# A change to a kernel

A Trainium2 kernel in raw Bass for eight cores. Each change is traced through the code before it is run; then its result is given, and at the end why.

## The inputs

From the reference program:

~~~python
D_MODEL = 1024
BATCH = 1
SEQ = 512
DEPTH = 1
N_META = 16
D_RNN = D_MODEL
N_RNN_BLOCKS = 4
RNN_BLOCK = D_RNN // N_RNN_BLOCKS
CONV_WIDTH = 4
LRU_C = 8.0
POOL_WINDOWS = (2, 4, 8, 16)
N_POOL_GROUPS = len(POOL_WINDOWS)
D_POOL = D_MODEL // 2
POOL_GROUP = D_POOL // N_POOL_GROUPS
N_BRANCH = 2
D_IN_PROJ = 2 * D_RNN + D_POOL + N_BRANCH * D_MODEL
PEER_HEADS = 8
PEER_NKEYS = 128
N_EXPERTS = PEER_NKEYS * PEER_NKEYS
PEER_DK = 256
PEER_HALF = PEER_DK // 2
PEER_TOPK = 16
PEER_TOKENS_PER_STEP = 256
ALPHA = (2.0 * DEPTH) ** 0.25
BETA = (8.0 * DEPTH) ** -0.25
LN_EPS = 1e-5
kernel_name = "hybrid_rglru_pool_peer_deepnorm"
_drawn_inputs = setup_inputs
def setup_inputs(seed: int = 0) -> dict:
    key = jax.random.key(seed)
    ks = jax.random.split(key, 26)
    f32 = jnp.float32
    nrm = lambda k, shape, scale: jax.random.normal(k, shape, f32) * scale
    L = DEPTH
    u_a = jax.random.uniform(ks[11], (L, D_RNN), f32, minval=0.9, maxval=0.999)
    a_base = u_a ** (1.0 / LRU_C)
    return {
        "x": nrm(ks[0], (BATCH, SEQ, D_MODEL), 1.0),
        "meta": nrm(ks[1], (N_META, D_MODEL), 1.0),
        "ln_in_g": 1.0 + nrm(ks[2], (D_MODEL,), 0.02),
        "ln_in_b": nrm(ks[3], (D_MODEL,), 0.02),
        "w_in": nrm(ks[4], (L, D_MODEL, D_IN_PROJ), D_MODEL ** -0.5),
        "conv_w": nrm(ks[5], (L, CONV_WIDTH, D_RNN), CONV_WIDTH ** -0.5),
        "conv_b": nrm(ks[6], (L, D_RNN), 0.01),
        "w_rg": nrm(ks[7], (L, N_RNN_BLOCKS, RNN_BLOCK, RNN_BLOCK), RNN_BLOCK ** -0.5),
        "b_rg": nrm(ks[8], (L, N_RNN_BLOCKS, RNN_BLOCK), 0.01),
        "w_ig": nrm(ks[9], (L, N_RNN_BLOCKS, RNN_BLOCK, RNN_BLOCK), RNN_BLOCK ** -0.5),
        "b_ig": nrm(ks[10], (L, N_RNN_BLOCKS, RNN_BLOCK), 0.01),
        "lru_L": jnp.log(a_base) - jnp.log1p(-a_base),
        "w_proj_a": nrm(ks[12], (L, D_RNN, D_MODEL), D_RNN ** -0.5),
        "pool_w": nrm(ks[13], (L, N_POOL_GROUPS, POOL_GROUP, POOL_GROUP), POOL_GROUP ** -0.5),
        "pool_scale": 1.0 + nrm(ks[14], (L, D_POOL), 0.02),
        "w_proj_b": nrm(ks[15], (L, D_POOL, D_MODEL), D_POOL ** -0.5),
        "w_out": nrm(ks[16], (L, D_MODEL, D_MODEL), BETA * D_MODEL ** -0.5),
        "ln1_g": 1.0 + nrm(ks[17], (L, D_MODEL), 0.02),
        "ln1_b": nrm(ks[18], (L, D_MODEL), 0.02),
        "w_q": nrm(ks[19], (L, D_MODEL, PEER_HEADS * PEER_DK), D_MODEL ** -0.5),
        "sub_keys": nrm(ks[20], (L, PEER_HEADS, 2, PEER_NKEYS, PEER_HALF), PEER_HALF ** -0.5),
        "expert_u": nrm(ks[21], (L, N_EXPERTS, D_MODEL), D_MODEL ** -0.5),
        "expert_v": nrm(ks[22], (L, N_EXPERTS, D_MODEL), BETA),
        "ln2_g": 1.0 + nrm(ks[23], (L, D_MODEL), 0.02),
        "ln2_b": nrm(ks[24], (L, D_MODEL), 0.02),
    }
def setup_inputs(seed=0):
    import zlib
    import numpy as np
    out = dict(_drawn_inputs(seed))
    spreads = {}
    factors = {'b_rg': 46.517, 'b_ig': 35.107, 'pool_scale': 3.332, 'ln2_g': 8.487, 'ln2_b': 8.286}
    for name, (base, spread) in spreads.items():
        noise = np.random.default_rng([zlib.crc32(name.encode()), seed]).standard_normal(out[name].shape)
        drawn = base * np.exp(spread * noise) if base else spread * noise
        out[name] = __import__('jax').numpy.asarray(drawn.astype(out[name].dtype))
    for name, factor in factors.items():
        out[name] = (out[name] * factor).astype(out[name].dtype)
    return out
~~~

## The kernel

This version passes the check below. Parts that the changes do not touch are left out, as marked.

~~~python
from contextlib import ExitStack
# ... lines 2 to 8 stand in the diff
AX_X = mybir.AxisListType.X
CORES = 8
P = 128
D = 1024
HD = D // 2
META = 16
N = 512
OWN = N // CORES
SEQ = META + N
C = D // P
# ... lines 19 to 21 left out
PW = OWN + 16
HEADS = 8
KEYS = 128
# ... lines 25 to 28 left out
EPS = 1e-5
LRU_C = 8.0
NEG = -3.0e38
# ... lines 32 to 51 stand in the diff
    return [(kind, k) for kind, ends in (("gla", GLA_FILL), ("glb", GLB_FILL))
            for k in range(ends[fill - 1] if fill else 0, ends[fill])]
STREAM = ([("gr", 0), ("gr", 1), ("rnn", 0), ("gr", 2), ("rnn", 1)] + [("gr", k) for k in range(3, C)]
          + logits(0) + logits(1) + [("rnn", m) for m in range(2, 5)] + [("xp", k) for k in range(C // 2)] + logits(2)
          + [("rnn", m) for m in range(5, 8)] + logits(3) + [("rnn", m) for m in range(8, 11)] + logits(4)
          + [("rnn", 11)]
          + [("yb", k) for k in range(POOL_GROUPS)] + [("ya", k) for k in range(C)]
          + [(f"q{n}", k) for n in range(len(PIECES)) for k in range(len(PIECES[n]) * C // 2)])
# ... lines 60 to 66 stand in the diff
class Steps:
    def __init__(self, eng, sem):
        self.eng, self.sem, self.n = eng, sem, 0
    def done(self, ins):
        ins.then_inc(self.sem, 1)
        self.n += 1
    def wait(self):
        self.eng.wait_ge(self.sem, self.n)
def layer(nc, xs_d, ln_d, par_d, ident_d, pair_d, sel_d, iota_d, poolw_d, wgr_d, wgl_d, wxp_d, wrnn_d,
# ... lines 76 to 82 left out
    def place(name, shape, dt, cursor=top):
        t = nc.alloc_sbuf_tensor_at(name, shape, dt, offset=cursor[0])
        cursor[0] += size(shape)
        assert cursor[0] <= nc.sbuf_usable_end, (name, cursor[0] - nc.sbuf_usable_end)
        return t
    ring = place("ring", [P, RING, D], F32)
# ... lines 89 to 96 left out
    stats = place("stats", [P, NT, 12], F32)
    mv = place("mv", [P, NT, 2], F32)
    veps = place("veps", [P, NT], F32)
    sdev = place("sdev", [P, NT], F32)
    rstd = place("rstd", [P, NT], F32)
# ... lines 102 to 108 stand in the diff
    yat = place("yat", [P, C, OWN], F32)
    tha = place("tha", [P, HD], F32)
    thb = place("thb", [P, HD], F32)
    xp = thb
    poolw = place("poolw", [P, POOL_GROUPS, P], F32)
    poolt = place("poolt", [P, POOL_GROUPS, OWN], F32)
# ... lines 115 to 153 stand in the diff
    h1t = place("h1t", [P, HD], F32, r)
    q = place("q", [P, D], F32, r)
    qt = place("qt", [P, D], F32, r)
    final = place("final", [P, HD], F32, r)
# ... lines 158 to 172 left out
    ce = place("ce", [P, ROUNDS, TOPK], F32, r)
    wsum = place("wsum", [P, ROUNDS, 2], F32, r)
    wts = place("wts", [P, SLOTS], F32, r)
# ... lines 176 to 185 stand in the diff
            return ctx.enter_context(nc.semaphore(name))
        ring_in = [sem(f"ring_in{s}") for s in range(RING)]
        x_in = [sem(f"x_in{k}") for k in range(NT)]
        lnh_in, keys_in, wo_in, ident_in, par_in, const_in, pool_in = (
            sem(s) for s in ("lnh_in", "keys_in", "wo_in", "ident_in", "par_in", "const_in", "pool_in"))
# ... lines 191 to 212 stand in the diff
        h1t_done, h1t_act, h1t_dve, q_done, q_ready, qt_done, qt_ready, s_ready = (
            sem(s) for s in ("h1t_done", "h1t_act", "h1t_dve", "q_done", "q_ready", "qt_done", "qt_ready", "s_ready"))
        idx_ready, ce_ready, cexp_done = sem("idx_ready"), sem("ce_ready"), sem("cexp_done")
        uv_in = [sem(f"uv_in{s}") for s in range(BUFS)]
        last_v_in = sem("last_v_in")
        z_ready, gz_ready, diag_ready, v_used = (
            sem(s) for s in ("z_ready", "gz_ready", "diag_ready", "v_used"))
        out_ready, out_stored = sem("out_ready"), sem("out_stored")
        X_BANK, RI_BANK = (0, 1), (2, 3, 4)
        TR_BANK = ((6, 7), (2, 3), (4, 5), (2, 3), (4, 5))
        GR_BANK, GELT_BANK, GLA_BANK, GLB_BANK = 7, (7, 5), 6, 7
        XP_BANK, POOLT_BANK, MIXT_BANK, YB_BANK, YA_BANK, O_BANK = 5, 5, 5, 5, 4, 3
        MGT_BANK, PST_BANK, H1T_BANK = (0, 1), (1, 2), (2, 0)
        Q_BANK, QT_BANK, S_BANK, F_BANK = (3, 0, 2), (4, 1, 3), (5, 6, 4), 7
        QUARTERS = HD // 2
        def ring_slot(name):
            return POS[name] % RING
        def ring_full(name):
            return ring_in[ring_slot(name)], 16 * (POS[name] // RING + 1)
        def multiplied(kind):
            return used, max(CONSUMED[name] for name in STREAM if name[0] == kind)
        def rnn_multiplied(m):
            kind, k = RNN[m]
            return (x_done, X_AT[(k, 1)] + 1) if kind == "x" else (ri_done, 8 * k + 8)
        block = ctx.enter_context(nc.Block())
        @block.sync
        def _(sp):
            def source(name):
                kind, k = name
                rows = slice(k * P, (k + 1) * P)
                if kind == "rnn":
# ... lines 244 to 246 left out
                if kind[0] == "q":
                    return wq_d[k + sum(len(rounds) * C // 2 for rounds in PIECES[:int(kind[1])])]
                if kind in ("gla", "glb"):
                    return wgl_d["gla glb".split().index(kind), rows]
                return {"gr": wgr_d, "ya": wpa_d, "yb": wpb_d}[kind][rows]
            def stream(names):
                for name in names:
# ... lines 254 to 260 stand in the diff
                sp.dma_start(tile_rows(k), xs_d[row:row + rows, :]).then_inc(x_in[k], 16)
            for k in range(3):
                rows_in(k)
            stream(STREAM[:6])
            rows_in(3)
            stream(STREAM[6:7])
            rows_in(4)
            stream(STREAM[7:POS[("xp", 0)]])
            sp.dma_start(poolw[:, :, :], poolw_d).then_inc(pool_in, 16)
            for constant, source_d in ((pair, pair_d), (sel2, sel_d), (iota, iota_d)):
                sp.dma_start(constant[:, :], source_d).then_inc(const_in, 16)
            stream(STREAM[POS[("xp", 0)]:])
            sp.wait_ge(out_ready, 2)
            sp.dma_start(out_d.rearrange("t (h d) -> h t d", h=2), final[:, :]).then_inc(out_stored, 16)
            sp.wait_ge(out_stored, 16)
# ... lines 276 to 301 stand in the diff
                for half in range(2):
                    G.dma_start(h1dup[copy * OWN:(copy + 1) * OWN, half * HD:(half + 1) * HD],
                                h1[half * OWN:(half + 1) * OWN, :]).then_inc(h1dup_in, 16)
            for j in range(SLOTS):
# ... lines 306 to 311 left out
                if j < SLOTS - 1:
                    G.indirect_dma_start(uv[:, j % BUFS, :], None, uv_d,
                                         bass.IndirectOffsetOnAxis(ap=idx[:, j:j + 1], axis=0))\
                        .then_inc(uv_in[j % BUFS], 16)
                else:
                    rows = uv_d.rearrange("e (h d) -> (e h) d", h=2)
                    for half, arrived in enumerate((uv_in[j % BUFS], last_v_in)):
                        G.indirect_dma_start(uv[:, j % BUFS, half * D:(half + 1) * D], None, rows,
                                             bass.IndirectOffsetOnAxis(ap=last_idx[:, half:half + 1], axis=0))\
                            .then_inc(arrived, 16)
# ... lines 322 to 331 stand in the diff
                              tile[:, half * HD:(half + 1) * HD], start=start, stop=stop)
                return last
            def own_product(kind, ks, bank, stationary, total):
                for k in ks:
                    pe.wait_ge(*ring_full((kind, k)))
                    halves(bank, stationary(k), ring[:, ring_slot((kind, k)), :], k == 0, k == total - 1)\
                        .then_inc(used, 1)
            def own_rows(k):
                return ht32[:, k, PW - OWN:PW]
# ... lines 341 to 343 left out
            def row_transposes(t):
                pe.wait_ge(h_ready, t + 1)
                if t >= 3:
                    pe.wait_ge(rows_act, t - 1)
                    pe.wait_ge(rows_dve, t - 1)
                rows = TILES[t][1]
                per = C // len(TR_BANK[t])
                for b, bank in enumerate(TR_BANK[t]):
                    for k in range(per):
                        c = b * per + k
                        w = 512 // per
                        last = nc.tensor.transpose(ps[:, bank, k * w:k * w + rows],
                                                   tile_rows(t)[:, c * P:(c + 1) * P], ident[0:rows, 0:rows])
                    last.then_inc(tr_done, 1)
            def square_transposes(banks, src, done, at=0, squares=HD // P, per_bank=2, ready=None, first=None):
                for b in range(0, squares, per_bank):
                    if ready is not None:
                        pe.wait_ge(ready, b // per_bank + 1)
                    for j in range(b, min(b + per_bank, squares)):
                        out = ps[:, banks[j // per_bank], j % per_bank * P:(j % per_bank + 1) * P]
                        cols = slice(at + j * P, at + (j + 1) * P)
                        if first is None:
                            last = nc.tensor.transpose(out, src[:, cols], ident[:, :])
                        else:
                            mm(out, first[:, cols], ident[:, :], start=True, stop=False)
                            last = mm(out, src[:, cols], ident[:, :], start=False, stop=True)
                    last.then_inc(done, 1)
            def keep_warm(times, bank):
                for _ in range(times):
# ... lines 373 to 397 stand in the diff
                        if u >= len(RI_BANK):
                            pe.wait_ge(ri_evac, u - len(RI_BANK) + 1)
# ... lines 400 to 409 stand in the diff
            row_transposes(OWN_TILE)
            row_transposes(1)
            pe.wait_ge(rows_act, OWN_TILE + 1)
            pe.wait_ge(rows_dve, OWN_TILE + 1)
# ... lines 414 to 420 stand in the diff
            row_transposes(3)
            x_unit(1, 0)
# ... lines 423 to 429 stand in the diff
            square_transposes(GELT_BANK, gr, gelt_done)
            logits_of(1)
            x_chunk(2)
# ... lines 433 to 435 left out
            for k in range(C):
                name = ("xp", k // 2)
                if k % 2 == 0:
                    pe.wait_ge(*ring_full(name))
                for g in range(POOL_GROUPS):
                    if k == 0:
                        pe.wait_ge(pooled_ready, g + 1)
                    col = (k % 2) * HD + g * P
                    last = mm(ps[g % 2 * OWN:(g % 2 + 1) * OWN, XP_BANK, g // 2 * P:(g // 2 + 1) * P], pooled[g][:, k, :],
                              ring[:, ring_slot(name), col:col + P], start=k == 0 and g < 2, stop=k == C - 1 and g >= 2)
                if k % 2 == 1:
                    last.then_inc(used, 1)
# ... lines 448 to 455 left out
            for g in range(POOL_GROUPS):
                last = mm(ps[:, MIXT_BANK, g * OWN:(g + 1) * OWN], poolw[:, g, :], poolt[:, g, :],
                          start=True, stop=True)
            last.then_inc(mixt_done, 1)
# ... lines 460 to 469 left out
            for k in range(C):
                half = k // (C // 2)
                mm(ps[half * OWN:(half + 1) * OWN, O_BANK, (k % 4) * P:(k % 4 + 1) * P],
                   own_rows(k), alpha_ident[:, :], start=k % 4 == 0, stop=False)
            for c in range(C):
                pe.wait_ge(ya_ready, c + 1)
                own_product("ya", range(c, c + 1), YA_BANK, lambda k: yat[:, k, :], C)
            square_transposes(MGT_BANK, tha, mgt_done, ready=mrg_ready, first=thb)
            def chunk_of(t):
                def rows(k):
                    at = (k % 4) * P + (k // 4) * OWN
# ... lines 481 to 486 left out
            for k in range(C):
                last = halves(O_BANK, merged_rows(k), wo[:, k, :], False, k == C - 1)
            last.then_inc(o_done, 1)
# ... lines 490 to 492 left out
            mm(ps[:, PST_BANK[0], 0:2], pair[:, :], nstat[:, 0, 0:2], start=True, stop=True).then_inc(pst_done, 1)
# ... lines 494 to 499 left out
            for n, rounds in enumerate(PIECES):
                width, at = HEAD_COLS * len(rounds), HEAD_COLS * rounds[0]
                for k in range(C):
                    per = 2 // len(rounds)
                    name = (f"q{n}", k // per)
                    if k % per == 0:
                        pe.wait_ge(*ring_full(name))
                    for half in range(2):
                        col = (k % per) * 2 * width + half * width
                        last = mm(ps[half * OWN:(half + 1) * OWN, Q_BANK[n], 0:width], h1_rows(k),
                                  ring[:, ring_slot(name), col:col + width], start=k == 0, stop=k == C - 1)
                    if k % per == per - 1:
                        last.then_inc(used, 1)
                pe.wait_ge(q_ready, n + 1)
                square_transposes((QT_BANK[n],), q, qt_done, at, 2 * len(rounds), 4)
                pe.wait_ge(qt_ready, n + 1)
                pe.wait_ge(keys_in, 16)
                for i, rd in enumerate(rounds):
                    for p in range(2):
                        for half in range(2):
                            key = (4 * half + 2 * (rd % 2) + p) * KEYS
                            query = (2 * rd + p) * P + half * OWN
                            last = mm(ps[half * OWN:(half + 1) * OWN, S_BANK[n], (2 * i + p) * KEYS:(2 * i + p + 1) * KEYS],
                                      qt[:, query:query + OWN], keys[:, rd // 2, key:key + KEYS], start=True, stop=True)
                last.then_inc(s_ready, 1)
            mm(ps[:, F_BANK, :], alpha_ident[:, :], h1[:, :], start=True, stop=False)
            for j in range(SLOTS):
# ... lines 527 to 529 left out
                halves(F_BANK, diag[:, j % 2, :], uv[:, j % BUFS, D:2 * D], False, j == SLOTS - 1).then_inc(v_used, 1)
# ... lines 531 to 533 left out
            mm(ps[:, PST_BANK[1], 0:2], pair[:, :], nstat[:, 1, 0:2], start=True, stop=True).then_inc(pst_done, 1)
        @block.scalar
        def _(act):
            S_ = nc.scalar
            ch = Steps(act, act_step)
            S_.dma_start(ident[:, :], ident_d).then_inc(ident_in, 16)
            S_.dma_start(par[:, :], par_d).then_inc(par_in, 16)
            def deviation(t):
                rows = TILES[t][1]
                act.wait_ge(var_ready, t + 1)
# ... lines 544 to 563 stand in the diff
                if c >= 2:
                    act.wait_ge(conv_done, c - 1)
                S_.activation(xrp[:, c % 2, CONV - 1 + cols.start:CONV - 1 + cols.stop],
                              ps[:, X_BANK[u % 2], 0:cols.stop - cols.start], ACT.Copy).then_inc(x_evac, 1)
            act.wait_ge(one_ready, 1)
            ch.done(S_.activation(lam[:, 11, 1:2], lam[:, 11, 0:1], ACT.Sqrt))
            act.wait_ge(par_in, 16)
            deviation(OWN_TILE)
            deviation(1)
# ... lines 573 to 606 stand in the diff
                        act.wait_ge(ri_done, u + 1)
                        b = (o // 2) * C + 2 * n + o % 2
                        cols = SPAN[half]
                        S_.activation((RT, IT)[o // 2][:, (2 * n + o % 2) % 4, cols],
                                      ps[:, RI_BANK[u % len(RI_BANK)], 0:cols.stop - cols.start], ACT.Tanh,
                                      bias=halfb[:, b:b + 1], scale=0.5).then_inc(ri_evac, 1)
            def decayed(c):
                act.wait_ge(ri_evac, 8 * (c // 2) + 2 * (c % 2) + 2)
                if c >= 4:
                    act.wait_ge(ya_ready, c - 3)
                four = lam[:, 9, c:c + 1]
                ch.done(S_.activation(A[:, c % 4, :], RT[:, c % 4, :], ACT.Exp, bias=four, scale=four))
            def decay_tanh(c):
                minus = lam[:, 10, c:c + 1]
                ch.done(S_.activation(M[:, c % 4, :], RT[:, c % 4, :], ACT.Tanh, bias=minus, scale=minus))
            def squared_decay(c):
                eight, rt = lam[:, 8, c:c + 1], RT[:, c % 4, :]
                ch.wait()
                S_.activation(rt, rt, ACT.Exp, bias=eight, scale=eight).then_inc(a2_done, 1)
# ... lines 626 to 629 left out
            def multiplier(c):
                act.wait_ge(mm_done, c + 1)
                S_.activation(M[:, c % 4, :], M[:, c % 4, :], ACT.Sqrt).then_inc(mult_done, 1)
            def mixed_out():
                act.wait_ge(mixt_done, 1)
                for g in range(POOL_GROUPS):
                    S_.activation(mixt[:, g, :], ps[:, MIXT_BANK, g * OWN:(g + 1) * OWN], ACT.Copy,
                                  scale=par[:, PSC + g:PSC + g + 1]).then_inc(mixt_ready, 1)
            x_out(0, 1)
            x_out(1, 1)
            for b, bank in enumerate(GELT_BANK):
                act.wait_ge(gelt_done, b + 1)
# ... lines 642 to 656 stand in the diff
            decay(1)
            act.wait_ge(poolt_done, 1)
            S_.activation(poolt[:, :, :].rearrange("p g t -> p (g t)"), ps[:, POOLT_BANK, 0:POOL_GROUPS * OWN],
                          ACT.Copy).then_inc(poolt_ready, 1)
            for c in (4, 5):
# ... lines 662 to 669 stand in the diff
            for c in range(4):
                multiplier(c)
            x_out(6, 0)
# ... lines 673 to 682 stand in the diff
            gates_out(3, (0, 1))
            decayed(6)
            gates_out(3, (2,))
# ... lines 686 to 692 left out
            S_.activation(tha[:, :], ps[:, GLA_BANK, :], ACT.Tanh, scale=0.5).then_inc(th_ready, 1)
            act.wait_ge(*multiplied("glb"))
            S_.activation(thb[:, :], ps[:, GLB_BANK, :], ACT.Tanh, scale=0.5).then_inc(th_ready, 1)
            act.wait_ge(mgt_done, 1)
            S_.activation(mgt[:, 0:QUARTERS], ps[:, MGT_BANK[0], 0:QUARTERS], ACT.Copy, scale=0.5).then_inc(mgt_act, 1)
            def half_deviation(n):
                act.wait_ge(nvar_ready, n + 1)
                S_.activation(nstat[:, n, 7:8], nstat[:, n, 6:7], ACT.Sqrt).then_inc(nsd_ready, 1)
            half_deviation(0)
            act.wait_ge(h1t_done, 1)
            S_.activation(h1t[:, 0:QUARTERS], ps[:, H1T_BANK[0], 0:QUARTERS], ACT.Copy).then_inc(h1t_act, 1)
            for n, rounds in enumerate(PIECES):
                cols = slice(HEAD_COLS * rounds[0], HEAD_COLS * (rounds[-1] + 1))
                width = cols.stop - cols.start
                act.wait_ge(*multiplied(f"q{n}"))
                S_.activation(q[:, cols], ps[:, Q_BANK[n], 0:width], ACT.Copy).then_inc(q_ready, 1)
                act.wait_ge(qt_done, n + 1)
                S_.activation(qt[:, cols], ps[:, QT_BANK[n], 0:width], ACT.Copy).then_inc(qt_ready, 1)
            def weights_exp(rd):
                act.wait_ge(ce_ready, rd + 1)
                S_.activation(ce[:, rd, :], ce[:, rd, :], ACT.Exp).then_inc(cexp_done, 1)
            weights_exp(0)
            for j in range(SLOTS):
# ... lines 716 to 718 left out
                S_.activation(gz[:, j:j + 1], z[:, j:j + 1], ACT.Gelu_apprx_tanh).then_inc(gz_ready, 1)
            half_deviation(1)
        @block.vector
        def _(dve):
# ... lines 723 to 725 left out
            ch.done(V.memset(xrp[:, :, 0:CONV - 1], 0.0))
            ch.wait()
            def row_stats(t):
                rows = TILES[t][1]
                dve.wait_ge(x_in[t], 16)
                for h in range(2):
                    ch.done(V.bn_stats(stats[0:rows, t, 6 * h:6 * h + 6], tile_rows(t)[:, h * HD:(h + 1) * HD]))
# ... lines 733 to 735 left out
                V.tensor_scalar(veps[0:rows, t:t + 1], mv[0:rows, t, 1:2], EPS, None, ALU.add).then_inc(var_ready, 1)
            def row_norm(t):
                rows, row = TILES[t][1], tile_rows(t)
                dve.wait_ge(sd_ready, t + 1)
                ch.done(V.reciprocal(rstd[0:rows, t:t + 1], sdev[0:rows, t:t + 1]))
# ... lines 741 to 753 stand in the diff
                for c in range(C // 2, C):
                    ins = V.tensor_scalar(transposed_rows(t)[:, c, :],
                                          ps[:, TR_BANK[t][1], (c - C // 2) * P:(c - C // 2) * P + rows],
                                          par[:, GIN + c:GIN + c + 1], par[:, BIN + c:BIN + c + 1], ALU.mult, ALU.add)
                ins.then_inc(rows_dve, 1)
            row_stats(OWN_TILE)
            row_stats(1)
            row_norm(OWN_TILE)
            row_norm(1)
            dve.wait_ge(par_in, 16)
            transposed(OWN_TILE)
# ... lines 765 to 785 stand in the diff
                ch.done(V.tensor_tensor(total[:, :, window - 1:], before[:, :, window - 1:],
                                        before[:, :, window - 1 - back:PW - back], ALU.add))
                ch.wait()
                V.scalar_tensor_tensor(pooled[g][:, :, :], total[:, :, PW - OWN:], 1.0 / window, own, ALU.mult,
                                       ALU.subtract).then_inc(pooled_ready, 1)
                before = total
            def lru_constants():
                dve.wait_ge(lam_e, 1)
                e, s, z2, p = lam[:, 1, :], lam[:, 3, :], lam[:, 4, :], lam[:, 5, :]
                ch.done(V.tensor_scalar(lam[:, 2, :], e, 2.0, None, ALU.add))
                ch.done(V.tensor_scalar(halfb[:, :], par[:, BR:BR + 2 * C], 0.5, None, ALU.mult))
# ... lines 797 to 799 left out
                ch.done(V.tensor_tensor(s, s, e, ALU.mult))
                ch.wait()
                ch.done(V.tensor_tensor(z2, s, s, ALU.mult))
                ch.wait()
                ch.done(V.tensor_scalar(p, z2, 1.0 / 17.0, None, ALU.mult))
                for k in (15, 13, 11, 9, 7, 5, 3):
                    ch.wait()
                    ch.done(V.scalar_tensor_tensor(p, p, 1.0 / k, z2, ALU.add, ALU.mult))
                ch.wait()
                ch.done(V.scalar_tensor_tensor(p, p, 1.0, s, ALU.add, ALU.mult))
                ch.done(V.tensor_scalar(lam[:, 6, :], par[:, LL:LL + C], 0.0, LRU_C, ALU.min, ALU.mult))
                ch.wait()
                ch.done(V.scalar_tensor_tensor(lam[:, 8, :], p, -2.0 * LRU_C, lam[:, 6, :], ALU.mult, ALU.add))
                ch.wait()
                ch.done(V.tensor_scalar(lam[:, 9, :], lam[:, 8, :], 0.5, None, ALU.mult))
                ch.done(V.tensor_scalar(lam[:, 10, :], lam[:, 8, :], -0.5, None, ALU.mult))
                ch.wait()
                dve.sem_inc(lam_ready, 1)
# ... lines 818 to 824 stand in the diff
                w = [par[:, CW + CONV * c + k:CW + CONV * c + k + 1] for k in range(CONV)]
                ch.done(V.tensor_scalar(y, x[:, CONV - 1:], w[CONV - 1], par[:, CB + c:CB + c + 1],
                                        ALU.mult, ALU.add))
                for k in range(CONV - 2, -1, -1):
                    ch.wait()
                    ins = V.scalar_tensor_tensor(y, x[:, k:k + SEQ], w[k], y, ALU.mult, ALU.add)
                    if k:
# ... lines 832 to 845 stand in the diff
                starts = A[:, c % 4, 0:N].rearrange("p (m t) -> p m t", t=OWN)[:, 1:1 + RESETS, 0:1]
                ch.done(V.tensor_tensor(starts, starts, cut.unsqueeze(2), ALU.mult))
                V.scalar_tensor_tensor(M[:, c % 4, :], RT[:, c % 4, :], 1.0, M[:, c % 4, :], ALU.add, ALU.mult)\
                    .then_inc(mm_done, 1)
# ... lines 850 to 861 stand in the diff
                V.scalar_tensor_tensor(yat[:, c, :], M[:, c % 4, SEQ - OWN:SEQ], 0.5, gelt[:, at:at + OWN], ALU.mult,
                                       ALU.mult)\
                    .then_inc(ya_ready, 1)
# ... lines 865 to 880 stand in the diff
            recurrence(1)
# ... lines 882 to 889 stand in the diff
                    gated_input(c)
                for c in (2 * n, 2 * n + 1):
# ... lines 892 to 896 left out
            ch.done(V.scalar_tensor_tensor(thb[:, :], thb[:, :], 1.0, ps[:, YB_BANK, :], ALU.add, ALU.mult))
            dve.wait_ge(*multiplied("ya"))
            for half in range(2):
                cols = slice(half * QUARTERS, (half + 1) * QUARTERS)
                V.scalar_tensor_tensor(tha[:, cols], tha[:, cols], 1.0, ps[:, YA_BANK, cols], ALU.add, ALU.mult)\
                    .then_inc(mrg_ready, 1)
            dve.wait_ge(mgt_done, 2)
            V.tensor_scalar(mgt[:, QUARTERS:], ps[:, MGT_BANK[1], 0:QUARTERS], 0.5, None, ALU.mult).then_inc(mgt_dve, 1)
            def half_norm(n, row, bank, ready):
                st = nstat[:, n, :]
                ch.done(V.bn_stats(stats[:, n, 0:6], ps[:, bank, :]))
# ... lines 908 to 910 left out
                ch.done(V.tensor_copy(st[:, 2:4], ps[:, PST_BANK[n], 0:2]))
                ch.wait()
                ch.done(V.tensor_tensor(st[:, 4:5], st[:, 0:1], st[:, 2:3], ALU.subtract))
                ch.done(V.tensor_scalar(st[:, 5:6], st[:, 3:4], EPS, None, ALU.add))
                ch.wait()
                V.scalar_tensor_tensor(st[:, 6:7], st[:, 4:5], st[:, 4:5], st[:, 5:6], ALU.mult, ALU.add)\
                    .then_inc(nvar_ready, 1)
                dve.wait_ge(lnh_in, 32)
                ch.done(V.scalar_tensor_tensor(row, ps[:, bank, :], st[:, 2:3], lnh[:, n, 0, :],
                                               ALU.subtract, ALU.mult))
# ... lines 921 to 923 left out
                for half in range(2):
                    cols = slice(half * QUARTERS, (half + 1) * QUARTERS)
                    V.scalar_tensor_tensor(row[:, cols], row[:, cols], st[:, 8:9], lnh[:, n, 1, cols],
                                           ALU.mult, ALU.add).then_inc(ready, 1)
# ... lines 928 to 930 left out
            V.tensor_copy(h1t[:, QUARTERS:], ps[:, H1T_BANK[1], 0:QUARTERS]).then_inc(h1t_dve, 1)
            def decode(rd, at, bits):
# ... lines 933 to 960 left out
                V.scalar_tensor_tensor(idx[:, rd * TOPK + at + skip:rd * TOPK + at + 8], kk[:, 0, skip:], float(KEYS),
                                       kk[:, 1, skip:], ALU.mult, ALU.add).then_inc(idx_ready, 1)
# ... lines 963 to 966 left out
            def retrieve(rd):
                n = [rd in rounds for rounds in PIECES].index(True)
                at = 2 * (rd - PIECES[n][0])
# ... lines 970 to 1006 left out
                V.tensor_scalar(ce[:, rd, :], cv[:, :], cv[:, 0:1], None, ALU.subtract).then_inc(ce_ready, 1)
# ... lines 1008 to 1095 left out
    for core in range(CORES):
        rows = META + OWN * (core + 1)
# ... lines 1098 to 1111 left out
~~~

## The check

Each version is built for the chip and then run in the instruction-level simulator with its race detector on. The run must end, and the outputs must be finite and agree with the reference within bounds. A version can fail by a data race, a semaphore race, a deadlock, NaN or inf, wrong values, a read of memory that it has not written, or a refusal by the build. The simulator fills memory that was never written with NaN and refuses most reads of bytes that still belong to an earlier tile. The race detector takes semaphore waits and drains, with what follows from them, as order. Queue order serves between TensorE's matmuls and transposes, except in the row-tile case below; on another engine it does not order a compute instruction's write after an earlier compute instruction's read, whatever the distance. It also counts as data races, when nothing orders them, two engines on one PSUM bank and 32-partition quadrant, reads included; two matmuls from different row tiles of one tiling mode into one bank and quadrant; and two Pool instructions in which different Q7 cores both read or both write the same 16 partitions, the cores being counted from each operand's start partition. A wait on an engine's compute instruction covers its earlier compute instructions. Most reads of SBUF or PSUM bytes last written under another tensor's name are refused, padding included.

## Change 1, to the kernel above

~~~diff
--- before.py
+++ after.py
@@ -2,7 +2,6 @@
 import concourse.bass as bass
 from concourse import mybir
 F32 = mybir.dt.float32
-F32R = mybir.dt.float32r
 U32 = mybir.dt.uint32
 ALU = mybir.AluOpType
 ACT = mybir.ActivationFunctionType
@@ -32,20 +31,19 @@
 TILES = ((SEQ - OWN, OWN), (0, P), (P, P), (2 * P, P), (3 * P, SEQ - OWN - 3 * P))
 NT = len(TILES)
 OWN_TILE = 0
-SPLIT_ORDER = (1, 2, 0, 3, 4)
 SPAN = (slice(0, 2 * P), slice(2 * P, SEQ))
 X_UNITS = [(0, 0), (1, 0), (0, 1), (1, 1)] + [(c, half) for c in range(2, C) for half in range(2)]
 X_AT = {unit: u for u, unit in enumerate(X_UNITS)}
 CW, CB, BR, BI, LL, PSC, GIN, BIN, MASK = 0, 32, 40, 48, 56, 64, 68, 76, 84
 RESETS = N // OWN - 1
 NPAR = MASK + RESETS
-RING = 16
+RING = 18
 BUFS = 8
 PIECES = ((0,), (1,), (2, 3))
 HEAD_COLS = 2 * P
 GLA_FILL = (2, 3, 5, C, C)
 GLB_FILL = (0, 0, 0, 4, C)
-POOL_PRODUCTS = (6, 7)
+WO_AFTER = 12
 RETRIEVE_AT = {6 + TOPK * rd: rd + 1 for rd in range(ROUNDS - 1)}
 WARM = (16, 8, 16, 3, 8)
 def logits(fill):
@@ -60,7 +58,7 @@
 POS = {name: i for i, name in enumerate(STREAM)}
 CONSUMED = {}
 for _name in STREAM:
-    CONSUMED[_name] = 1 + sum((other[0] == "rnn") == (_name[0] == "rnn") for other in STREAM[:POS[_name]])
+    CONSUMED[_name] = 1 + sum(other[0] != "rnn" for other in STREAM[:POS[_name]])
 RNN = [("x", 0), ("x", 1), ("x", 2), ("x", 3), ("g", 0), ("x", 4), ("x", 5), ("g", 1), ("x", 6), ("x", 7),
        ("g", 2), ("g", 3)]
 RNN_AT = {name: m for m, name in enumerate(RNN)}
@@ -102,7 +100,6 @@
     nstat = place("nstat", [P, 2, 10], F32)
     h1 = place("h1", [P, HD], F32)
     htown = place("htown", [P, D], F32)
-    ht32 = place("ht32", [P, C, PW], F32)
     gr = place("gr", [P, HD], F32)
     gelt = gr
     mgt = gr
@@ -115,39 +112,33 @@
     mixt = place("mixt", [P, POOL_GROUPS, OWN], F32)
     region = top[0]
     r = [region]
-    ht_hi = place("ht_hi", [P, C, SEQ], F32R, r)
-    ht_lo = place("ht_lo", [P, C, SEQ], F32R, r)
-    whi = place("whi", [P, 2, D], F32R, r)
-    wlo = place("wlo", [P, 2, D], F32R, r)
+    ht = place("ht", [P, C, SEQ], F32, r)
+    ht32 = ht[:, :, SEQ - PW:SEQ]
     xrp = place("xrp", [P, 2, CONV - 1 + SEQ], F32, r)
-    xc_hi = place("xc_hi", [P, 4, SEQ], F32R, r)
-    xc_lo = place("xc_lo", [P, 4, SEQ], F32R, r)
     at_x = [r[0]]
-    X = place("X", [P, C, SEQ], F32, r)
-    at_a = r[0]
+    X = place("X", [P, 4, SEQ], F32, r)
     A = place("A", [P, 4, SEQ], F32, r)
-    at_m = [r[0]]
+    at_m = r[0]
     M = place("M", [P, 4, SEQ], F32, r)
     at_late = [r[0] + 2 * SEQ * 4]
     RT = place("RT", [P, 4, SEQ], F32, r)
     at_later = [r[0] + 2 * SEQ * 4]
     IT = place("IT", [P, 4, SEQ], F32, r)
+    wo = place("wo", [P, C, D], F32, r)
+    at_end = r[0]
+    lnh = place("lnh", [P, 2, 2, HD], F32, r)
+    keys = place("keys", [P, 2, D], F32, r)
     pooled = [place(f"pooled{g}", [P, C, OWN], F32, (at_late, at_later)[g // 2]) for g in range(POOL_GROUPS)]
-    sums = place("sums", [P, 2, C, PW], F32, [at_a])
+    sums = place("sums", [P, 2, C, PW], F32, [at_m])
     assert 2 * C * PW <= 4 * SEQ and 2 * C * OWN <= 2 * SEQ
     htok = place("htok", [P, NT - 1, D], F32, at_x)
+    assert at_x[0] <= at_m
     def tile_rows(t):
         rows = TILES[t][1]
         return htown[0:rows, :] if t == OWN_TILE else htok[0:rows, t - 1, :]
-    h32 = place("h32", [P, 2, C, P], F32, at_m)
-    assert at_x[0] <= at_a and at_m[0] <= at_a + 8 * SEQ * 4
     def transposed_rows(t):
-        rows = TILES[t][1]
-        return ht32[:, :, PW - OWN:PW] if t == OWN_TILE else h32[:, (t - 1) % 2, :, 0:rows]
-    r = [region]
-    wo = place("wo", [P, C, D], F32, r)
-    assert r[0] <= region + 2 * C * SEQ * 4
-    r_after_wo = r
+        row, rows = TILES[t]
+        return ht[:, :, row:row + rows]
     r = [region]
     h1dup = place("h1dup", [P, D], F32, r)
     junk = place("junk", [P, D], F32, r)
@@ -176,10 +167,8 @@
     z = place("z", [P, SLOTS], F32, r)
     gz = place("gz", [P, SLOTS], F32, r)
     diag = place("diag", [P, 2, OWN], F32, r)
-    r = [max(r[0], r_after_wo[0])]
-    lnh = place("lnh", [P, 2, 2, HD], F32, r)
-    keys = place("keys", [P, 2, D], F32, r)
     uv = place("uv", [P, BUFS, 2 * D], F32, r)
+    assert r[0] <= at_end
     with ExitStack() as ctx:
         ps = ctx.enter_context(nc.psum_tensor("ps", [P, 8, 512], F32))
         def sem(name):
@@ -191,22 +180,18 @@
         o_done, h1dup_in = sem("o_done"), sem("h1dup_in")
         alpha_ready = sem("alpha_ready")
         used = sem("used")
-        rnn_hi, rnn_split = sem("rnn_hi"), sem("rnn_split")
         dve_step, act_step = sem("dve_step"), sem("act_step")
         one_ready = sem("one_ready")
         var_ready, sd_ready, h_ready = sem("var_ready"), sem("sd_ready"), sem("h_ready")
-        tr_done, rows_act, rows_dve, ht_hi_done, ht_split = (
-            sem(s) for s in ("tr_done", "rows_act", "rows_dve", "ht_hi_done", "ht_split"))
+        tr_done, rows_act, rows_dve = (sem(s) for s in ("tr_done", "rows_act", "rows_dve"))
         gr_ready, gelt_done, gelt_ready, th_ready = (
             sem(s) for s in ("gr_ready", "gelt_done", "gelt_ready", "th_ready"))
         lam_e, lam_ready = sem("lam_e"), sem("lam_ready")
-        x_done, x_evac, conv_done, xc_hi_done, xc_split = (
-            sem(s) for s in ("x_done", "x_evac", "conv_done", "xc_hi_done", "xc_split"))
+        x_done, x_evac, conv_done = (sem(s) for s in ("x_done", "x_evac", "conv_done"))
         ri_done, ri_evac, gi_done, a2_done, mm_done, mult_done, ya_ready = (
             sem(s) for s in ("ri_done", "ri_evac", "gi_done", "a2_done", "mm_done", "mult_done", "ya_ready"))
         pooled_ready, xp_ready, poolt_done, poolt_ready, mixt_done, mixt_ready = (
             sem(s) for s in ("pooled_ready", "xp_ready", "poolt_done", "poolt_ready", "mixt_done", "mixt_ready"))
-        b_ready = sem("b_ready")
         mrg_ready, mgt_done, mgt_act, mgt_dve = (sem(s) for s in ("mrg_ready", "mgt_done", "mgt_act", "mgt_dve"))
         pst_ready, pst_done, nvar_ready, nsd_ready, h1_ready = (
             sem(s) for s in ("pst_ready", "pst_done", "nvar_ready", "nsd_ready", "h1_ready"))
@@ -254,7 +239,10 @@
                     i = POS[name]
                     if i >= RING:
                         last = STREAM[i - RING]
-                        sp.wait_ge(rnn_split if last[0] == "rnn" else used, CONSUMED[last])
+                        if last[0] == "rnn":
+                            sp.wait_ge(*rnn_multiplied(last[1]))
+                        else:
+                            sp.wait_ge(used, CONSUMED[last])
                     sp.dma_start(ring[:, i % RING, :], source(name)).then_inc(ring_in[i % RING], 16)
             def rows_in(k):
                 row, rows = TILES[k]
@@ -276,26 +264,12 @@
         @block.gpsimd
         def _(pool):
             G = nc.gpsimd
-            for m in range(len(RNN)):
-                raw = ring[:, ring_slot(("rnn", m)), :]
-                pool.wait_ge(*ring_full(("rnn", m)))
-                if m >= 2:
-                    pool.wait_ge(*rnn_multiplied(m - 2))
-                G.tensor_scalar(whi[:, m % 2, :], raw, 1.0, 0.0, ALU.mult, ALU.add).then_inc(rnn_hi, 1)
-                pool.wait_ge(rnn_hi, m + 1)
-                G.tensor_tensor(wlo[:, m % 2, :], raw, whi[:, m % 2, :].bitcast(F32), ALU.subtract)\
-                    .then_inc(rnn_split, 1)
-            pool.wait_ge(x_done, len(X_UNITS))
+            pool.wait_ge(x_done, WO_AFTER)
             for k in range(C):
                 G.dma_start(wo[:, k, :], wo_d[k * P:(k + 1) * P, :]).then_inc(wo_in, 16)
-            pool.wait_ge(*rnn_multiplied(len(RNN) - 1))
             for half in range(2):
                 G.dma_start(lnh[half * OWN:(half + 1) * OWN, :, :, :].rearrange("p n k d -> p (n k d)"),
                             ln_d[half:half + 1, :].partition_broadcast(OWN)).then_inc(lnh_in, 16)
-            for c in POOL_PRODUCTS:
-                pool.wait_ge(mult_done, c + 1)
-                pool.wait_ge(gi_done, c + 1)
-                G.tensor_tensor(X[:, c, :], X[:, c, :], M[:, c % 4, :], ALU.mult).then_inc(b_ready, 1)
             G.dma_start(keys[:, :, :], keys_d).then_inc(keys_in, 16)
             pool.wait_ge(h1_ready, 2)
             for copy in range(2):
@@ -322,10 +296,6 @@
         @block.tensor
         def _(pe):
             mm = nc.tensor.matmul
-            def three(out, lhi, llo, rhi, rlo, start, stop):
-                mm(out, lhi, rhi, start=start, stop=False)
-                mm(out, lhi, rlo, start=False, stop=False)
-                return mm(out, llo, rhi, start=False, stop=stop)
             def halves(bank, stationary, tile, start, stop):
                 for half in range(2):
                     last = mm(ps[half * OWN:(half + 1) * OWN, bank, :], stationary,
@@ -373,25 +343,23 @@
                     nc.tensor.transpose(ps[:, bank, 0:P], ident[:, :], ident[:, :])
             def x_unit(c, half):
                 u, m = X_AT[(c, half)], RNN_AT[("x", c)]
-                pe.wait_ge(rnn_split, m + 1)
+                pe.wait_ge(*ring_full(("rnn", m)))
                 if u >= 2:
                     pe.wait_ge(x_evac, u - 1)
                 cols = SPAN[half]
                 out = ps[:, X_BANK[u % 2], 0:cols.stop - cols.start]
+                tile = ring[:, ring_slot(("rnn", m)), :]
                 for k in range(C):
-                    if u == 0 and k == C // 2:
-                        pe.wait_ge(ht_split, 4)
-                    w = slice(k * P, (k + 1) * P)
-                    last = three(out, whi[:, m % 2, w], wlo[:, m % 2, w], ht_hi[:, k, cols], ht_lo[:, k, cols],
-                                 k == 0, k == C - 1)
+                    last = mm(out, tile[:, k * P:(k + 1) * P], ht[:, k, cols], start=k == 0, stop=k == C - 1)
                 last.then_inc(x_done, 1)
             def x_chunk(c):
                 x_unit(c, 0)
                 x_unit(c, 1)
             def gates_of(n):
                 m = RNN_AT[("g", n)]
-                pe.wait_ge(rnn_split, m + 1)
-                pe.wait_ge(xc_split, 2 * n + 2)
+                pe.wait_ge(*ring_full(("rnn", m)))
+                pe.wait_ge(conv_done, 2 * n + 2)
+                tile = ring[:, ring_slot(("rnn", m)), :]
                 for o in range(4):
                     for half in range(2):
                         u = 8 * n + 2 * o + half
@@ -400,10 +368,8 @@
                         cols = SPAN[half]
                         for kc in range(2):
                             at = (o // 2) * 512 + kc * 256 + (o % 2) * P
-                            x = (2 * n + kc) % 4
-                            last = three(ps[:, RI_BANK[u % len(RI_BANK)], 0:cols.stop - cols.start],
-                                         whi[:, m % 2, at:at + P], wlo[:, m % 2, at:at + P],
-                                         xc_hi[:, x, cols], xc_lo[:, x, cols], kc == 0, kc == 1)
+                            last = mm(ps[:, RI_BANK[u % len(RI_BANK)], 0:cols.stop - cols.start],
+                                      tile[:, at:at + P], X[:, (2 * n + kc) % 4, cols], start=kc == 0, stop=kc == 1)
                         last.then_inc(ri_done, 1)
             pe.wait_ge(ident_in, 16)
             keep_warm(WARM[0], X_BANK[0])
@@ -414,7 +380,8 @@
             own_product("gr", range(2), GR_BANK, own_rows, C)
             row_transposes(2)
             own_product("gr", range(2, 4), GR_BANK, own_rows, C)
-            pe.wait_ge(ht_split, 3)
+            pe.wait_ge(rows_act, 3)
+            pe.wait_ge(rows_dve, 3)
             x_unit(0, 0)
             own_product("gr", range(4, 5), GR_BANK, own_rows, C)
             own_product("gr", range(5, 6), GR_BANK, own_rows, C)
@@ -423,7 +390,8 @@
             row_transposes(4)
             own_product("gr", range(6, C), GR_BANK, own_rows, C)
             logits_of(0)
-            pe.wait_ge(ht_split, 2 * NT)
+            pe.wait_ge(rows_act, NT)
+            pe.wait_ge(rows_dve, NT)
             x_unit(0, 1)
             x_unit(1, 1)
             pe.wait_ge(gr_ready, 1)
@@ -544,20 +512,11 @@
                 S_.activation(sdev[0:rows, t:t + 1], veps[0:rows, t:t + 1], ACT.Sqrt).then_inc(sd_ready, 1)
             def transposed(t):
                 rows = TILES[t][1]
-                if t >= 3:
-                    act.wait_ge(ht_split, 2 * (SPLIT_ORDER.index(t - 2) + 1))
                 act.wait_ge(tr_done, 2 * t + 1)
                 for c in range(C // 2):
                     ins = S_.activation(transposed_rows(t)[:, c, :], ps[:, TR_BANK[t][0], c * P:c * P + rows],
                                         ACT.Identity, bias=par[:, BIN + c:BIN + c + 1], scale=par[:, GIN + c:GIN + c + 1])
                 ins.then_inc(rows_act, 1)
-            def rows_high(t):
-                row, rows = TILES[t]
-                for b in range(2):
-                    act.wait_ge((rows_act, rows_dve)[b], t + 1)
-                    chunks = slice(b * C // 2, (b + 1) * C // 2)
-                    S_.activation(ht_hi[:, chunks, row:row + rows], transposed_rows(t)[:, chunks, :], ACT.Copy)\
-                        .then_inc(ht_hi_done, 1)
             def x_out(c, half):
                 u, cols = X_AT[(c, half)], SPAN[half]
                 act.wait_ge(x_done, u + 1)
@@ -573,34 +532,22 @@
             transposed(OWN_TILE)
             transposed(1)
             deviation(2)
-            rows_high(1)
             transposed(2)
-            rows_high(2)
-            rows_high(OWN_TILE)
             deviation(3)
             x_out(0, 0)
             transposed(3)
             deviation(4)
-            rows_high(3)
             x_out(1, 0)
             transposed(4)
-            rows_high(4)
-            S_.activation(ht32[:, :, 0:PW - OWN], transposed_rows(4)[:, :, TILES[4][1] - (PW - OWN):], ACT.Copy)\
-                .then_inc(rows_act, 1)
             act.wait_ge(*multiplied("gr"))
             S_.activation(gr[:, :], ps[:, GR_BANK, :], ACT.Gelu_apprx_tanh).then_inc(gr_ready, 1)
             ch.done(S_.activation(lam[:, 0, :], par[:, LL:LL + C], ACT.Abs))
             ch.wait()
             S_.activation(lam[:, 1, :], lam[:, 0, :], ACT.Exp, scale=-1.0).then_inc(lam_e, 1)
-            def xc_high(c):
-                act.wait_ge(conv_done, c + 1)
-                if c >= 4:
-                    act.wait_ge(ri_done, 8 * ((c - 4) // 2) + 8)
-                S_.activation(xc_hi[:, c % 4, :], X[:, c, :], ACT.Copy).then_inc(xc_hi_done, 1)
             def gates_out(n, outputs=range(4)):
                 if n >= 2:
                     act.wait_ge(mm_done, 2 * n - 2)
-                    act.wait_ge(gi_done, 2 * n - 2)
+                    act.wait_ge(ya_ready, 2 * n - 2)
                 for o in outputs:
                     for half in range(2):
                         u = 8 * n + 2 * o + half
@@ -642,15 +589,11 @@
                 S_.activation(gelt[:, b * QUARTERS:(b + 1) * QUARTERS], ps[:, bank, 0:QUARTERS], ACT.Copy)\
                     .then_inc(gelt_ready, 1)
             x_out(2, 0)
-            xc_high(0)
-            xc_high(1)
             x_out(2, 1)
             x_out(3, 0)
             x_out(3, 1)
             act.wait_ge(lam_ready, 1)
             gates_out(0)
-            for c in (2, 3):
-                xc_high(c)
             decay(0)
             act.wait_ge(*multiplied("xp"))
             S_.activation(xp[:, 0:QUARTERS], ps[:, XP_BANK, 0:QUARTERS], ACT.Copy).then_inc(xp_ready, 1)
@@ -662,8 +605,6 @@
                 x_out(c, 0)
                 x_out(c, 1)
             gates_out(1)
-            for c in (4, 5):
-                xc_high(c)
             for c in (2, 3):
                 decay(c)
             mixed_out()
@@ -673,10 +614,8 @@
             x_out(6, 1)
             ch.done(S_.activation(lam[:, 11, 1:2], lam[:, 11, 0:1], ACT.Tanh))
             x_out(7, 0)
-            xc_high(6)
             x_out(7, 1)
             gates_out(2, range(3))
-            xc_high(7)
             gates_out(2, (3,))
             decay(4)
             decay(5)
@@ -741,13 +680,6 @@
                 ch.wait()
                 V.tensor_scalar(row, row, mv[0:rows, t, 0:1], rstd[0:rows, t:t + 1], ALU.subtract, ALU.mult)\
                     .then_inc(h_ready, 1)
-            def rows_low(t):
-                row, rows = TILES[t]
-                for b in range(2):
-                    dve.wait_ge(ht_hi_done, 2 * SPLIT_ORDER.index(t) + b + 1)
-                    chunks = slice(b * C // 2, (b + 1) * C // 2)
-                    V.tensor_tensor(ht_lo[:, chunks, row:row + rows], transposed_rows(t)[:, chunks, :],
-                                    ht_hi[:, chunks, row:row + rows].bitcast(F32), ALU.subtract).then_inc(ht_split, 1)
             def transposed(t):
                 rows = TILES[t][1]
                 dve.wait_ge(tr_done, 2 * t + 2)
@@ -765,21 +697,17 @@
             row_stats(2)
             row_norm(2)
             transposed(1)
-            rows_low(1)
             transposed(2)
-            rows_low(2)
-            rows_low(OWN_TILE)
             row_stats(3)
             row_norm(3)
             row_stats(4)
             transposed(3)
             row_norm(4)
-            rows_low(3)
             transposed(4)
-            rows_low(4)
             dve.wait_ge(ident_in, 16)
             V.tensor_scalar(alpha_ident[:, :], ident[:, :], ALPHA, None, ALU.mult).then_inc(alpha_ready, 1)
-            dve.wait_ge(rows_act, NT + 1)
+            dve.wait_ge(rows_act, NT)
+            dve.wait_ge(rows_dve, NT)
             before, own = ht32, ht32[:, :, PW - OWN:]
             for g, window in enumerate(WINDOWS):
                 total, back = sums[:, g % 2, :, :], window // 2
@@ -818,7 +746,10 @@
             cut = par[:, MASK:MASK + RESETS]
             def conv(c):
                 dve.wait_ge(x_evac, X_AT[(c, 1)] + 1)
-                x, y = xrp[:, c % 2, :], X[:, c, :]
+                if c >= 4:
+                    dve.wait_ge(ri_done, 8 * ((c - 4) // 2) + 8)
+                    dve.wait_ge(gi_done, c - 3)
+                x, y = xrp[:, c % 2, :], X[:, c % 4, :]
                 halo = x[:, OWN:OWN + RESETS * OWN].rearrange("p (m t) -> p m t", t=OWN)[:, :, 0:CONV - 1]
                 ch.done(V.tensor_tensor(halo, halo, cut.unsqueeze(2).to_broadcast([P, RESETS, CONV - 1]), ALU.mult))
                 ch.wait()
@@ -832,14 +763,9 @@
                         ch.done(ins)
                     else:
                         ins.then_inc(conv_done, 1)
-            def xc_low(c):
-                dve.wait_ge(xc_hi_done, c + 1)
-                V.tensor_tensor(xc_lo[:, c % 4, :], X[:, c, :], xc_hi[:, c % 4, :].bitcast(F32), ALU.subtract)\
-                    .then_inc(xc_split, 1)
             def gated_input(c):
                 dve.wait_ge(ri_evac, 8 * (c // 2) + 4 + 2 * (c % 2) + 2)
-                dve.wait_ge(xc_split, c + 1)
-                V.scalar_tensor_tensor(X[:, c, :], IT[:, c % 4, :], 1.0, X[:, c, :], ALU.add, ALU.mult)\
+                V.scalar_tensor_tensor(IT[:, c % 4, :], IT[:, c % 4, :], 1.0, X[:, c % 4, :], ALU.add, ALU.mult)\
                     .then_inc(gi_done, 1)
             def squared_multiplier(c):
                 dve.wait_ge(a2_done, c + 1)
@@ -850,12 +776,9 @@
             def recurrence(c):
                 dve.wait_ge(mult_done, c + 1)
                 dve.wait_ge(gi_done, c + 1)
-                if c in POOL_PRODUCTS:
-                    dve.wait_ge(b_ready, POOL_PRODUCTS.index(c) + 1)
-                else:
-                    ch.done(V.tensor_tensor(X[:, c, :], X[:, c, :], M[:, c % 4, :], ALU.mult))
-                    ch.wait()
-                ch.done(V.tensor_tensor_scan(M[:, c % 4, :], A[:, c % 4, :], X[:, c, :], 0.0, ALU.mult, ALU.add))
+                ch.done(V.tensor_tensor(IT[:, c % 4, :], IT[:, c % 4, :], M[:, c % 4, :], ALU.mult))
+                ch.wait()
+                ch.done(V.tensor_tensor_scan(M[:, c % 4, :], A[:, c % 4, :], IT[:, c % 4, :], 0.0, ALU.mult, ALU.add))
                 ch.wait()
                 dve.wait_ge(gelt_ready, 2)
                 at = (c % 4) * P + (c // 4) * OWN
@@ -865,16 +788,12 @@
             dve.wait_ge(par_in, 16)
             conv(0)
             conv(1)
-            xc_low(0)
-            xc_low(1)
             lru_constants()
             for n in range(2):
                 conv(2 * n + 2)
                 conv(2 * n + 3)
                 for c in (2 * n, 2 * n + 1):
                     gated_input(c)
-                xc_low(2 * n + 2)
-                xc_low(2 * n + 3)
                 for c in (2 * n, 2 * n + 1):
                     squared_multiplier(c)
             recurrence(0)
@@ -882,8 +801,6 @@
             conv(6)
             recurrence(2)
             conv(7)
-            xc_low(6)
-            xc_low(7)
             recurrence(3)
             for n in (2, 3):
                 for c in (2 * n, 2 * n + 1):
~~~

### Trace

1. The diff, hunk by hunk.
- Constants: `F32R`, `SPLIT_ORDER` and `POOL_PRODUCTS` go, `WO_AFTER = 12` comes, and `RING` becomes 18. `CONSUMED` counts only non-rnn names.
- Memory: one `ht` [P,8,528] F32 with `ht32` as a view. `X` has 4 slots. `sums` lies at `M`, `wo`/`lnh`/`keys` follow `IT`, and `uv` joins the late tensors.
- Semaphores: `rnn_hi`, `rnn_split`, `ht_hi_done`, `ht_split`, `xc_hi_done`, `xc_split`, `b_ready` go.
- SP: rnn slots are freed by `rnn_multiplied`.
- Pool: splits and products go. `wo` waits on `x_done` 12.
- TensorE: single F32 products from `ring`, `ht`, `X`; waits are on `rows_act`, `rows_dve`, `conv_done`.
- ScalarE: `rows_high`, `xc_high` and the halo copy go. `gates_out` waits on `ya_ready`.
- VectorE: `rows_low`, `xc_low` go. `conv` gets two waits; `gated_input` and `recurrence` use `IT`.

2. Space. The new region is ht 16896 + xrp 4256 + five tensors of 8448 (42240) + wo 32768 + lnh 8192 + keys 8192 = 112544. The old one was 33792 + 16384 + 4256 + 16896 + 16896 + 33792 = 122016. The ring adds 8192 and the old `ht32` frees 2560. The net is −3840 bytes against the passing top, so the usable end is safe.
`assert r[0] <= at_end`: at_end is region + 96160. The printed late tensors are 20480 (h1dup, junk, h1t, q, qt, final) + 1568 (ce, wsum, wts, z, gz, diag) + uv 65536 = 87584. That leaves 8576 for omitted lines 158 to 172. Those lines are left out; small retrieval scratch should fit, but this stays unproved.

3. Overlays. htok takes 16384 bytes from X's start, and X + A is 16896, so `at_x[0] <= at_m` holds. Does conv(0) overwrite htok too early? It waits `x_evac` 3, hence x_done 3, which is x_unit(0,1). TensorE issues that after `row_transposes(4)`, and matmuls complete in order. A is written later still.
sums needs 5120 of M's 8448 bytes. The first M write is `decay_tanh(0)`, after `lam_ready`, which VectorE raises after a `ch.wait()` later than all pooling. The pooled tensors sit in slots 2 and 3 of RT/IT, first overwritten by gates_out(1), after ScalarE waited on `multiplied("xp")`. These close.

4. Contents of `ht`. Tiles give columns 464..527, 0..127, 128..255, 256..383, 384..463, so all 528 are written. The view starts at 448 and holds the last 16 of tile 4 and the own 64, as the removed copy did. ScalarE writes chunks 0..3, VectorE 4..7. x_unit(0,0) reads 0..255 and needs tiles 0, 1, 2: `rows_act` 3 and `rows_dve` 3. x_unit(1,0) reads the same. x_unit(0,1) reads 256..527 after both reach NT = 5. Pooling waits both at 5, covering VectorE's own writes. The own products wait for 1.

5. Bank safety after losing `ht_split`. RI banks 2, 3, 4 and XP bank 5 were transpose banks; the readers of their row transposes are covered by the TensorE waits at NT. Transposes of tile 3 reuse banks 2, 3 after counts of 2. The X banks keep `x_evac`. No new PSUM neighbour appears.

6. Ring. Positions: rnn0 2, rnn1 4, rnn2..4 13..15, xp 16..19, rnn5..7 22..24, rnn8..10 32..34, rnn11 39, yb 40..43, ya 44..51. Position 18 waits gr0. Position 20 (gla3) waits rnn0, x_done 3, and x_unit(0,1) needs only positions up to 11. Position 22 (x4) waits x_done 4. Position 31 (glb3) waits x2, 33 (x7) waits g0 at ri_done 8, 42 waits g1 at ri_done 16, and 57 waits g3. Each freed item is multiplied from data with an earlier position. TensorE lines 433 to 435 are left out, but the stream order matches the products shown.
Can a `ring_full` wait be met by another fill? A slot's second DMA is issued only after its product, itself after the wait on the first fill, so two fills never fly together.

7. The four-slot X. gates_of(n) waits `conv_done` 2n+2. conv(4) overwrites slot 0 after ri_done 8 (TensorE readers) and gi_done 1 (VectorE reader). conv(5) waits 8 and 2, conv(6) 16 and 3, conv(7) 16 and 4. All those gi increments come from VectorE instructions already issued, since gated_input(2), (3) precede conv(6).
Does `gated_input(0)` read X without ordering against its own queue's conv? It waits ri_evac 6, from ScalarE after ri_done 6, from TensorE after conv_done 2. The chain is complete. For c=7 ri_evac 32 implies conv_done 8.

8. IT reuse. gated_input(c) writes IT slot c%4, and recurrence(c) waits gi_done c+1, multiplies in place, waits, scans, waits, then raises `ya_ready`. gates_out(2) rewrites slots 0, 1 after ya_ready 2; gates_out(3) rewrites 2, 3 after 4. RT's readers are covered by mm_done. All operands start at partition 0, so the Trainium skill's quadrant hang for VectorE does not arise.

9. Deadlock in that loop? ScalarE runs multiplier(0..3), x_out(6), x_out(7), then gates_out(2), needing ya_ready 2. VectorE runs recurrence(0), (1) first, with mult_done 2 already coming. conv(6) then needs x_evac of chunk 6, issued before gates_out(2), and ri_done 16 from g1, already evacuated. conv(7) follows recurrence(2) and needs x_out(7), also earlier; x_out(7,0) wants conv_done 6, from conv(5). gates_out(3) needs ya_ready 4: recurrence(3) follows conv(7) and needs mult_done 4. No cycle. Earlier, conv(4) waits ri_done 8, drained by gates_out(0) before x_out(4).

10. Late overwrites. `own_rows` now lies under h1dup, junk and later names, and is read by the alpha products in O_BANK. h1t is written after h1t_done, h1dup after h1_ready; both follow o_done, which TensorE raises after those products. uv overlaps, among others, M, RT, IT and wo. Pool gathers follow h1_ready 2, which VectorE raises after o_done and after its last scan. lnh and keys start at at_end, past uv. Omitted scratch writes belong to retrieval after h1.

11. Pool. `wo` has bytes of its own until uv, so x_done 12 is only timing. lnh and keys too. `b_ready` has no remaining printed waiter.

12. Operands. F32 ring tiles against F32 `ht` and `X`, 256 or 272 columns, one bank. Full F32 replaces the three-term split, so values should not worsen.

13. Weighing. No race, cycle or stale read was found. The riskiest new access is conv(4) overwriting X slot 0, closed by `dve.wait_ge(ri_done, 8 * ((c - 4) // 2) + 8)` and `dve.wait_ge(gi_done, c - 3)`. What remains is the late assert with omitted sizes. The forecast is a pass.

Verdict before the run: it passes the check (chance of passing: 88 in 100).

### Result

The version passed the check. It also gave the right result on a Trainium2 chip.

## Why change 1 passed

A near version failed with a data race:

~~~text
RaceCondition: Single-core race (core 0)
WRITE(lnh_114) without proper synchronization with prior op READ(X_75) which is DVE instruction #150, but this WRITE is only synchronized with DVE instructions through #143. The current op is SDMA packets on SWDGE queue 0 (qPoolDynamic) engines 0,1,2,3,4,5,6,7,8,9,10,11,12,13,14,15 (#8 on engine 0).
[cut]
~~~

From that version to this one:

~~~diff
--- before.py
+++ after.py
@@ -126,4 +126,7 @@
     IT = place("IT", [P, 4, SEQ], F32, r)
     wo = place("wo", [P, C, D], F32, r)
+    at_end = r[0]
+    lnh = place("lnh", [P, 2, 2, HD], F32, r)
+    keys = place("keys", [P, 2, D], F32, r)
     pooled = [place(f"pooled{g}", [P, C, OWN], F32, (at_late, at_later)[g // 2]) for g in range(POOL_GROUPS)]
     sums = place("sums", [P, 2, C, PW], F32, [at_m])
@@ -165,7 +168,6 @@
     gz = place("gz", [P, SLOTS], F32, r)
     diag = place("diag", [P, 2, OWN], F32, r)
-    lnh = place("lnh", [P, 2, 2, HD], F32, r)
-    keys = place("keys", [P, 2, D], F32, r)
     uv = place("uv", [P, BUFS, 2 * D], F32, r)
+    assert r[0] <= at_end
     with ExitStack() as ctx:
         ps = ctx.enter_context(nc.psum_tensor("ps", [P, 8, 512], F32))
@@ -266,5 +268,4 @@
             for k in range(C):
                 G.dma_start(wo[:, k, :], wo_d[k * P:(k + 1) * P, :]).then_inc(wo_in, 16)
-            pool.wait_ge(*rnn_multiplied(len(RNN) - 1))
             for half in range(2):
                 G.dma_start(lnh[half * OWN:(half + 1) * OWN, :, :, :].rearrange("p n k d -> p (n k d)"),
~~~

The likeliest place to break was the load of `lnh`, which Pool issues long before the recurrence ends. It holds because `lnh` now follows `wo` in the early layout. With `at_end = r[0]` taken there, `assert r[0] <= at_end` keeps every late tensor, `uv` included, below it. So `pool.wait_ge(x_done, WO_AFTER)` need not order the load after any reader of X.

In the near version `lnh` came after `diag`. The printed late tensors alone put it at least 22048 bytes into the region, while X spans 21152 to 29600. Its wait, `rnn_multiplied(len(RNN) - 1)`, is ri_done 32. That covers TensorE's gate products and the conv instructions before them, but not VectorE's later reads of X. The message names X and `lnh`, and says the write is ordered only through DVE #143 while the read is #150. That read is likely a `gated_input` of a last chunk.

The kernel before the change had the same wait, but started `lnh` no lower than the end of `wo`, 32768 bytes in. There it overlaid the old `ht` and split-weight buffers, not X.

The deciding rule is in the message: a DMA write must be ordered after an engine's earlier read of the same bytes.

The trace in hindsight. Steps 10 and 11 decided it: they give `lnh` and `keys` bytes of their own, "past uv". Step 7 closed the reuse of X's four slots. One detail of step 4 is false: `x_unit(0, 0)` reads columns 0..255, which are tiles 1 and 2 only, since tile 0 holds columns 464..527; the wait for 3 covers tile 0 merely because it is done first. Step 10's list of what `uv` overlaps also leaves out X and A, whose last readers on VectorE, the last `gated_input` and the last scan, are covered by the same wait. Neither changes the forecast.

Step 2 left the late assert open; 96160 − 87584 = 8576 bytes remain for the omitted scratch, and the build settles that it fits. Steps 2 and 10 rested on left-out lines about that scratch, its size and when it is written; step 6 rested on left-out TensorE lines. The pass settles all three for the simulator. The trace never asked why the removed `rnn_multiplied` wait had been there, though its layout argument makes that wait unnecessary.

To carry over. When a change moves buffers in a hand-laid overlay and alters the wait before an early DMA load, find every tensor under the load's destination and check the wait against the last reader on each engine, not only TensorE's.
